# A change to a kernel

A Trainium2 kernel in raw Bass. Each change is traced through the code before it is run; then its result is given, and at the end why.

## The inputs

From the reference program:

~~~python
D_MODEL = 1024
BATCH = 1
SEQ = 1024
DEPTH = 2
GRID_W = 64
CTX_LEN = 256
HEAD_DIM = 64
ROPE_THETA = 10000.0
EPS = 1e-6
Q_BLOCK = 128
NEG_INF = -1e30
ATTN_SCALE = HEAD_DIM ** -0.5
A_HEADS = 8
A_KV_HEADS = 2
B_HEADS = 8
B_KV_HEADS = 2
B_WINDOW = 128
C_WIDTH = 512
C_CONV = 31
D_HEADS = 8
NA_KH = 8
NA_KW = 16
A_Q = A_HEADS * HEAD_DIM
A_KV = A_KV_HEADS * HEAD_DIM
B_Q = B_HEADS * HEAD_DIM
B_KV = B_KV_HEADS * HEAD_DIM
D_W = D_HEADS * HEAD_DIM
EVEN_WIDTHS = (A_Q, A_KV, A_KV, A_Q, B_Q, B_KV, B_KV, B_Q)
ODD_WIDTHS = (C_WIDTH, C_WIDTH, C_WIDTH, D_W, D_W, D_W, D_W)
EVEN_IN = sum(EVEN_WIDTHS)
ODD_IN = sum(ODD_WIDTHS)
EVEN_MIX = A_Q + B_Q
ODD_MIX = C_WIDTH + D_W
DEPTH_2 = 1
CHUNK = 64
N_MIXERS = 4
GLA_HEADS = 4
GLA_DK = (D_MODEL // 2) // GLA_HEADS
GLA_DV = D_MODEL // GLA_HEADS
GLA_GATE_RANK = 16
GLA_TAU = 16.0
GLA_IN = 2 * GLA_HEADS * GLA_DK + 2 * GLA_HEADS * GLA_DV + GLA_GATE_RANK
POOL_WINDOWS = (2, 4, 8, 16)
POOL_GROUPS = len(POOL_WINDOWS)
def setup_inputs(seed=0):
    out = dict(first_inputs(seed))
    for name, value in second_inputs(seed + 1).items():
        if name != "x":
            out[name + "_2"] = value
    return out
def setup_inputs(seed=0):
    import zlib
    import numpy as np
    out = dict(_drawn_inputs(seed))
    spreads = {}
    factors = {'mod_b': 3.976,
     'norm_g': 5.072,
     'a_q_gain': 8.0,
     'a_k_gain': 8.0,
     'b_sink': 8.0,
     'c_dw_b': 8.0,
     'c_ln_g': 7.54,
     'c_ln_b': 8.0,
     'd_rpb': 8.0,
     'ffn_norm_w_2': 4.266,
     'final_norm_w_2': 2.838,
     'gla_norm_w_2': 4.95,
     'ffn_conv_b_2': 4.321}
    for name, (base, spread) in spreads.items():
        noise = np.random.default_rng([zlib.crc32(name.encode()), seed]).standard_normal(out[name].shape)
        drawn = base * np.exp(spread * noise) if base else spread * noise
        out[name] = __import__('jax').numpy.asarray(drawn.astype(out[name].dtype))
    for name, factor in factors.items():
        out[name] = (out[name] * factor).astype(out[name].dtype)
    return out
~~~

## The kernel

This version passes the check below. Parts that the changes do not touch are left out, as marked.

~~~python
from contextlib import ExitStack
import concourse.bass as bass
from concourse import mybir
from concourse.alu_op_type import AluOpType as ALU
ACT = mybir.ActivationFunctionType
F32 = mybir.dt.float32
AX_X = mybir.AxisListType.X
P = 128
LAT, CTX, D = 1024, 256, 1024
TOK = LAT + CTX
KT = D // P
BANK = 512
SLOT = 3 * BANK
HEADS, DH, QT = 8, 64, LAT // P
# ... lines 15 to 33 left out
VEC = [("c", 16), ("mod_b", 48), ("norm_g", 16), ("q_gain", 1), ("k_gain", 1), ("sink", 8), ("conv_w", 4 * CONV),
       ("conv_b", 4), ("ln_g", 4), ("ln_b", 4), ("final_g", 8), ("mix_g", 8), ("ffn_g", 8), ("out_g", 8),
# ... lines 36 to 57 left out
def product_tiles():
    out = [("n0", "nrm", 0), ("mod0", "mod", 0)]
    for ph in ("evA", "evB"):
# ... lines 61 to 68 left out
    out += [("n1", "nrm", 0)]
# ... lines 70 to 73 left out
    out += [("n2", "nrm", 0), ("n3", "nrm", 0)]
# ... lines 75 to 78 left out
    out += [("n4", "nrm", 0)]
    out += [("n5", "nrm", 0)]
# ... lines 81 to 112 left out
def program(nc, wall, wdown, wglr, wgate2, vec, xl_in, xc_in, consts, ropes, bmask, dmask, rpb, out):
    with ExitStack() as ctx:
        def sb(name, shape):
            return ctx.enter_context(nc.sbuf_tensor(name, shape, F32))
        def sem(name):
            return ctx.enter_context(nc.semaphore(name))
        XL = sb("x_lat", [P, KT, LAT])
# ... lines 120 to 126 left out
        MA = sb("mod_scale", [P, 2, KT, 2])
# ... lines 128 to 135 left out
        ps = ctx.enter_context(nc.psum_tensor("ps", [P, 8 * BANK], F32))
# ... lines 137 to 145 left out
        def vcol(name, i=0, n=1):
            return V[:, VOFF[name] + i:VOFF[name] + i + n]
# ... lines 148 to 183 left out
        XFLAT = XL[:, :, :].rearrange("p k n -> p (k n)")
# ... lines 185 to 203 left out
        def NSQ(ph, k):
            return {"n0": SQ, "n1": SQ, "n2": area(14336, 2, LAT), "n3": area(22648, 2, LAT),
                    "n4": area(12288, 2, LAT), "n5": area(34816, 2, LAT)}[ph][:, k % 2, :]
        def NRS(ph):
            return {"n0": RS, "n1": RS, "n2": area(12288, LAT), "n3": area(17408, LAT), "n4": area(14336, LAT),
                    "n5": area(39936, LAT)}[ph]
# ... lines 210 to 248 left out
        w_mod = sem("mod_weights_used")
        late_in = [sem(f"mod_weights{m}_{m + 1}_and_late_weights_in") for m in (4, 6, 8)]
        down_in = [sem(f"mod_weights{m}_{m + 1}_and_down_weights_{x}_in")
                   for m, x in ((10, "a11_a12"), (12, "a21_a22"), (14, "rest"))]
        mod_in = late_in + down_in
        late_t = sem("late_mod_rows_summed")
        late_d = sem("late_mod_dve_step")
        ps_ready = sem("product_ready")
        ps_free = [sem(f"product_slot{i}_free") for i in range(2)]
        dve_done = sem("dve_step")
        act_done = sem("act_step")
        pool_done = sem("pool_step")
        first_loads = sem("vectors_and_constants_in")
        x_in = [sem(f"residual_pair{i}_in") for i in range(KT // 2)]
        rope_in = sem("rope_in")
        table_in = sem("bias_table_expanded")
        small_in = sem("gla_small_in")
        bmask_in = sem("band_mask_in")
        dmask_in = [sem(f"grid_mask_in{i}") for i in range(2)]
        bias_in = [[sem(f"bias_rows_in{i}_heads{2 * q}_{2 * q + 1}") for q in range(4)] for i in range(2)]
        bias_ready = sem("bias_ready")
        silu_c = sem("silu_c_ready")
        mod_ready = sem("modulation_ready")
        late_mod_read = sem("late_modulation_sums_read")
        rows_in_sbuf = sem("modulation_rows_in_sbuf")
        x_done = sem("residual_written")
        sq_ready = sem("squares_ready")
        sq_used = sem("squares_summed")
        ms_ready = sem("mean_square_ready")
        sd_ready = sem("root_ready")
        hn = sem("normed_ready")
        rs_small = sem("norm_reciprocals_ready")
        rs_wide = sem("norm_reciprocals_broadcast")
# ... lines 282 to 287 stand in the diff
        v_ready = sem("v_ready")
        outs = sem("outputs_written")
        raw_ready = sem("raw_evacuated")
        u_zero = sem("pads_zeroed")
        sig_ready = sem("sigmoid_ready")
        u_done = sem("conv_inputs_ready")
        conv_done = sem("conv_ready")
        ln_sub = sem("centred_ready")
        ln_mul = sem("ln_scaled")
        ln_act = sem("ln_silu_ready")
        mix_ready = sem("conv_mix_ready")
        v_used = sem("gla_value_weights_used")
        glr_ready = sem("glr_ready")
        zb_ready = sem("z_ready")
        sp_ready = sem("softplus_ready")
        gc_ready = sem("gate_sums_ready")
        ge_ready = sem("gate_exps_ready")
        kd_ready = sem("decayed_k_ready")
        kt_ready = sem("k_transposed")
        kt_free = sem("k_t_evacuated")
        kv_ready = sem("chunk_kv_ready")
        st_ready = sem("state_ready")
        o_ready = sem("chunk_out_ready")
        oe_ready = sem("gla_out_evacuated")
        gm_ready = sem("gla_mix_ready")
        p5_copied = sem("pair_fifth_product_copied")
        gates_ready = sem("gate_tiles_ready")
        gate_ctx = sem("gate_context_products_ready")
        gn_sq = sem("gla_head_squares_ready")
        gn_sum = sem("gla_head_squares_added")
        gn_ps = sem("gla_head_sums_ready")
        gn_ms = sem("gla_head_mean_square_ready")
        gn_sd = sem("gla_head_root_ready")
# ... lines 321 to 340 left out
        def tile(ph, kind, i=0):
            t = TINDEX[(ph, kind, i)]
            return t, slot(t)
        NORM_CTX = ("n0", "n1")
        X_BASE = {"n1": 0, "n2": 8, "n4": 16, "n5": 24}
        G_BASE = {"dk_ctx": 0, "cg_end": 10, "od_end": 24, "gla_end": 40}
        H_READY_OUT = 32
        RS_STEP = {"n1": 1, "n2": 2, "n4": 3, "n5": 4}
        SQU_BASE, b = {}, 0
        for name, n in [("n0", 7), ("n1", 6), ("ln", 3), ("n2", 6), ("n4", 6), ("n5", 6)]:
# ... lines 351 to 353 left out
        sq_order = [("n0", 8), ("evA", 5), ("n1", 8), ("ln", 4), ("n2", 8), ("n4", 8), ("n5", 8)]
# ... lines 355 to 358 left out
        ms_order = [("n0", 1), ("evA", 5), ("n1", 1), ("ln", 1), ("n2", 1), ("n4", 1), ("n5", 1)]
# ... lines 360 to 365 left out
        LOW = [XL[:, k, :] for k in range(KT)] + [area(SCR + 1024 * i, 1024) for i in range(6)]
# ... lines 367 to 522 left out
        def _(sp):
# ... lines 524 to 531 left out
            for g in range(NW):
                if g == MOD0 + 2:
                    sp.dma_start(ROPE, ropes).then_inc(rope_in, 16)
                if g == GBASE["evO"]:
# ... lines 536 to 541 left out
                    for m in range(KT):
                        if m < KT // 2:
                            sp.dma_start(XCv[:, 2 * m:2 * m + 2, :], xc_in[:, 2 * m:2 * m + 2, :]).then_inc(x_in[m], 16)
                            sp.dma_start(XL[:, 2 * m:2 * m + 2, :], xl_in[:, 2 * m:2 * m + 2, :]).then_inc(x_in[m], 16)
# ... lines 546 to 552 left out
                if g == GBASE["od"] + 2:
                    sp.wait_ge(hn, 2 * KT)
                    for k in range(0, KT, 2):
                        sp.dma_start(x_store[:, k:k + 2, :], XL[:, k:k + 2, :]).then_inc(x_saved, 16)
                if g == GBASE["odO"] + WSLOTS:
                    sp.wait_ge(x_saved, 16 * (KT // 2))
                    sp.wait_ge(d_mixed, QT)
                    for k in range(0, KT, 2):
                        sp.dma_start(XL[:, k:k + 2, :], x_store[:, k:k + 2, :]).then_inc(x_in[k // 2], 16)
                if g == GBASE["gla"] + 12:
                    sp.wait_ge(x_scaled, KT)
                    for k in range(0, KT, 2):
                        sp.dma_start(x_store[:, k:k + 2, :], XL[:, k:k + 2, :]).then_inc(x_saved, 16)
                if g == GBASE["glaO"] + 2:
                    sp.wait_ge(u_u3, PAIR0["glaR"] + 4)
                    sp.dma_start(XL[:, 0:2, :], x_store[:, 0:2, :]).then_inc(x_in[0], 16)
                if g == GBASE["glaO"] + 4:
                    for k in range(2, KT, 2):
                        sp.dma_start(XL[:, k:k + 2, :], x_store[:, k:k + 2, :]).then_inc(x_in[k // 2], 16)
# ... lines 572 to 576 left out
                if g in FIRST_X:
                    k = 2 * FIRST_X.index(g)
                    sp.dma_start(XL[:, k:k + 2, :], xl_in[:, k:k + 2, :]).then_inc(x_in[k // 2], 16)
                    sp.dma_start(XCv[:, k:k + 2, :], xc_in[:, k:k + 2, :]).then_inc(x_in[k // 2], 16)
                if g in (GBASE["up"], GBASE["up"] + 1, GBASE["up"] + 2, GBASE["up"] + 3):
                    k = 2 * (g - GBASE["up"])
                    sp.wait_ge(x_done, X_BASE["n4"] + k + 2)
                    sp.dma_start(x_store[:, k:k + 2, :], XL[:, k:k + 2, :]).then_inc(x_saved, 16)
# ... lines 585 to 589 left out
            def residual_back(k):
                sp.dma_start(XL[:, k:k + 2, :], x_store[:, k:k + 2, :]).then_inc(x_in[k // 2], 16)
# ... lines 592 to 595 left out
                    down_load(0, second, part)
            sp.wait_ge(u_u3, up_end)
            sp.wait_ge(x_saved, 24 * KT)
            for k in (0, 2):
                residual_back(k)
            sp.wait_ge(u_c12, up_end)
            sp.wait_ge(w_sums, 4 * up_end)
            for second in range(2):
                if second:
                    sp.wait_ge(fc_ready, UP_T)
                down_load(0, second, 2)
            for p in range(1, KT // 2):
                q = d0 + p
                if p == 1:
                    sp.wait_ge(fm_ready, UP_T // 2)
                    sp.wait_ge(down_in[0], 64)
                else:
                    sp.wait_ge(u_c11, q)
                    sp.wait_ge(w_sums, 4 * q)
                for part in range(2):
                    down_load(p, 0, part)
                if p == 1:
                    sp.wait_ge(down_in[1], 64)
                else:
                    sp.wait_ge(u_u3, q)
                for part in range(2):
                    down_load(p, 1, part)
                if p == 1:
                    sp.wait_ge(u_u3, q)
                    sp.wait_ge(w_sums, 4 * q)
                    for k in (4, 6):
                        residual_back(k)
# ... lines 628 to 635 stand in the diff
        def _(pool):
            def gate_weight_sums(ph):
                for j in range(2):
                    q = PAIR0[ph] + j
                    a1, a2 = [W[:, ring_of(even_weight(ph, f"g{2 * j + x}")) % WSLOTS] for x in range(2)]
                    for x in range(2):
                        r = ring_of(even_weight(ph, f"g{2 * j + x}"))
                        pool.wait_ge(w_in[r % WSLOTS], 16 * (r // WSLOTS + 1))
                    if j:
                        pool.wait_ge(u_u3, q)
                    pool.tensor_tensor(EV_S1, a2[:, 0:4, :], a2[:, 4:8, :], ALU.add).then_inc(w_sums, 1)
                    pool.tensor_tensor(EV_S3, a1[:, 0:4, :], a2[:, 0:4, :], ALU.subtract).then_inc(w_sums, 1)
                    pool.wait_ge(w_sums, 4 * q + 1)
                    if j:
                        pool.wait_ge(u_c12, q)
                    pool.tensor_tensor(EV_S24, EV_S1, a1[:, 0:4, :], ALU.subtract).then_inc(w_sums, 1)
                    pool.wait_ge(w_sums, 4 * q + 3)
                    pool.wait_ge(u_u2, q + 1)
                    pool.tensor_tensor(EV_S24, a1[:, 4:8, :], EV_S24, ALU.subtract).then_inc(w_sums, 1)
            pool.wait_ge(hn, KT)
            gate_weight_sums("evA")
            pool.wait_ge(soft["A"]["exped"], 1)
            src = bass.AP(rpb.tensor, RPB_AT(0, 0), [[31, HEADS * RPB_ROWS], [-1, GRID], [1, GRID]])
            pool.dma_start(expanded.rearrange("h r q k -> (h r) q k"), src).then_inc(table_in, 16)
            def prob_sums(at):
                for n, (g, j) in enumerate(at["items"]):
                    if j == 0:
                        continue
                    pool.wait_ge(at["exped"], n + 1)
                    ring = at["ring"]
                    total = at["sums"][g % 2]
                    if j == 1:
# ... lines 668 to 798 left out
                for x in range(2):
                    r = ring_of(g + x)
                    pool.wait_ge(w_in[r % WSLOTS], 16 * (r // WSLOTS + 1))
                if j == 0:
                    pool.wait_ge(gm_ready, 8)
                else:
                    pool.wait_ge(u_u3, q)
                pool.tensor_tensor(S1, a2[:, 0:4, :], a2[:, 4:8, :], ALU.add).then_inc(w_sums, 1)
                pool.tensor_tensor(S3, a1[:, 0:4, :], a2[:, 0:4, :], ALU.subtract).then_inc(w_sums, 1)
                if j:
                    pool.wait_ge(u_c12, q)
                pool.wait_ge(w_sums, 4 * q + 1)
                pool.tensor_tensor(S24, S1, a1[:, 0:4, :], ALU.subtract).then_inc(w_sums, 1)
                pool.wait_ge(w_sums, 4 * q + 3)
                pool.wait_ge(u_u2, q + 1)
                pool.tensor_tensor(S24, a1[:, 4:8, :], S24, ALU.subtract).then_inc(w_sums, 1)
            for p in range(KT // 2):
                q = PAIR0["down"] + p
                a11, a12, a21, a22 = DOWN_A[p > 0]
                pool.wait_ge(down_in[1], 32 * (p + 2))
                if p == 0:
                    pool.wait_ge(fc_ready, UP_T - 2)
                else:
                    pool.wait_ge(u_u2, q)
                pool.tensor_tensor(DOWN_S1, a21, a22, ALU.add).then_inc(w_sums, 1)
                pool.wait_ge(down_in[0], 32 * (p + 2))
                pool.wait_ge(w_sums, 4 * q + 1)
                pool.tensor_tensor(a21, a11, a21, ALU.subtract).then_inc(w_sums, 1)
                if p == 0:
                    pool.wait_ge(fc_ready, UP_T)
                pool.tensor_tensor(DOWN_S2, DOWN_S1, a11, ALU.subtract).then_inc(w_sums, 1)
                pool.wait_ge(w_sums, 4 * q + 3)
# ... lines 831 to 836 stand in the diff
                if t >= 2:
                    pe.wait_ge(ps_free[t % 2], t // 2)
            def wait_weight(g):
                pe.wait_ge(w_in[ring_of(g) % WSLOTS], 16 * (ring_of(g) // WSLOTS + 1))
            def product(key, g, rhs, chunks, k_ready=None):
                t, o = tile(*key)
                wait_weight(g)
                wait_slot(t)
                for k in range(KT):
                    if k_ready:
                        pe.wait_ge(*k_ready(k))
                    for c, n in chunks:
                        mm = pe.matmul(ps[:, o + c:o + c + n], W[:, ring_of(g) % WSLOTS, k, :], rhs(k, c, n),
                                       start=(k == 0), stop=(k == KT - 1))
                mm.then_inc(ps_ready, 1)
            def block_product(bank, weights, tokens, start):
                for k in range(4):
                    mm = pe.matmul(ps[:, bank * BANK:(bank + 1) * BANK], weights[:, k, :], tokens[:, k, :],
                                   start=(start and k == 0), stop=(k == 3), skip_group_check=True)
                return mm
            full = ((0, 512), (512, 512), (LAT, CTX))
            lat = ((0, 512), (512, 512))
            def hrow(k, c, n):
                return H[:, k, c:c + n]
            def first_norm_sums():
                t, o = tile("n0", "nrm")
                wait_slot(t)
                pe.wait_ge(sq_used, SQU_BASE["n0"] + KT - 1)
                for c, n in full:
                    mm = pe.matmul(ps[:, o + c:o + c + n], ONES, NRS("n0")[:, c:c + n], start=True, stop=True)
                mm.then_inc(ps_ready, 1)
            def token_sums(col, sums, last, blocks, used, used_at, ready, ready_at):
                for src, s, v, at in ((sums, used, used_at, col), (last, ready, ready_at, col + 32)):
                    pe.wait_ge(s, v)
                    for b in range(blocks):
                        mm = pe.matmul(ps[:, at + 2 * b:at + 2 * b + P], src[:, b * P:(b + 1) * P], ONES,
                                       start=True, stop=True)
                return mm
            def keep_warm(at, n):
                for _ in range(n):
                    pe.matmul(ps[:, at:at + 3 * P], ONES, CST[:, 0:3 * P], start=True, stop=True)
            def over_partitions(o, r, blocks):
                for b in range(blocks):
                    mm = pe.transpose(ps[:, o + b * P:o + (b + 1) * P], RT[:, r + b:r + b + 1].to_broadcast([P, P]), IDENT)
                return mm
            def norm_sums(ph):
                t, o = tile(ph, "nrm")
                wait_slot(t)
                blocks = (TOK if ph in NORM_CTX else LAT) // P
                keep_warm(4 * BANK, {"n1": 2, "n2": 3, "n4": 3, "n5": 0}[ph])
                mm = token_sums(o + TOK, NRS(ph), NSQ(ph, KT - 1), blocks, sq_used, SQU_BASE[ph] + KT - 2, sq_ready,
                                SQ_BASE[ph] + KT)
                if ph == "n2":
                    mm = token_sums(o + TOK + 64, NRS("n3"), NSQ("n3", KT - 1), blocks, fsq_used, KT - 2, fsq_ready, KT)
                mm.then_inc(ps_ready, 1)
                pe.wait_ge(rs_small, RS_STEP[ph])
                if ph == "n2":
                    t3, o3 = tile("n3", "nrm")
                    wait_slot(t3)
                    over_partitions(o3, 8, blocks).then_inc(ps_ready, 1)
                over_partitions(o, 0, blocks).then_inc(rs_wide, 1)
                keep_warm(OB, {"n1": 4, "n2": 1, "n4": 2, "n5": 0}[ph])
            def group_sums(ph, i, mat, parts, chunks, o, sqs):
                for j in range(parts):
                    for c, n in chunks:
                        mm = pe.matmul(ps[:, o + c:o + c + n], mat, sqs(j)[:, c:c + n], start=(j == 0), stop=(j == parts - 1))
                return mm
            pe.wait_ge(first_loads, 32)
            pe.wait_ge(silu_c, 2)
            t, o = tile("mod0", "mod")
            def row_sums(q):
                if q == 0:
                    pe.wait_ge(dve_done, 3)
                pe.wait_ge(rows_in_sbuf, q + 1)
                for m in range(4 * q, 4 * q + 4):
                    mm = pe.matmul(ps[:, OB + 2 * m:OB + 2 * m + 2], MROW[:, m * P:(m + 1) * P], ROW_SUM, start=True, stop=True)
                return mm
            for m in range(MOD0):
                if m == MOD0 // 2:
                    first_norm_sums()
                weights, landed = mod_weights(m)
                pe.wait_ge(*landed)
                for k in range(KT):
                    r = slice(32 * (k % 4), 32 * (k % 4) + 32)
                    mm = pe.matmul(mod_rows(m)[r, :], SC32[:, k, :], weights[:, k, :], start=(k < 4), stop=(k >= 4))
                mm.then_inc(w_mod, 1)
                if m >= MOD0 - 3:
                    row_sums(m - (MOD0 - 3))
                    keep_warm(3 * BANK, 1)
            row_sums(MOD0 // 4 - 1).then_inc(ps_ready, 1)
            keep_warm(3 * BANK, 3)
            n_late = [0]
            def late_modulation(i0, n):
                if n_late[0]:
                    pe.wait_ge(late_mod_read, n_late[0])
                n_late[0] += 1
                for i in range(n):
# ... lines 934 to 982 left out
            def even_half(ph, first):
# ... lines 984 to 990 left out
                for m, name in enumerate(("q0", "q1", "q2", "q3", "k")):
                    if first or m:
                        product((ph, "qk", m), even_weight(ph, name), hrow, full,
                                (lambda k: (h_ready, k + 1)) if first and m == 0 else None)
# ... lines 995 to 1049 left out
            def grid_attention(t_next):
# ... lines 1051 to 1081 left out
                def values(u):
# ... lines 1083 to 1088 left out
                    tiles = d_tiles(qt)
                    for i in range(tiles):
                        kt = d_keys(qt, i)
                        for a in range(2):
                            h = 2 * j + a
                            mm = pe.matmul(ps[64 * a:64 * a + 64, o:o + P], DV[:, kt, h * DH:(h + 1) * DH],
                                           DPT[:, u % 2, (tiles * a + i) * P:(tiles * a + i + 1) * P],
                                           start=(j == 0 and i == 0), stop=(i == tiles - 1), skip_group_check=True)
# ... lines 1097 to 1248 left out
            for x, kind in enumerate(("cgl", "cv")):
                product(("od", kind, 0), g0 + x, hrow, lat, None if x else (lambda k: (h_ready, 8 + k + 1)))
# ... lines 1251 to 1332 left out
            output_pairs("odO", TINDEX[("n2", "nrm", 0)])
# ... lines 1334 to 1386 left out
            for k in range(KT):
                pe.wait_ge(h_ready, 16 + k + 1)
# ... lines 1389 to 1565 left out
            output_pairs("glaO", TINDEX[("n4", "nrm", 0)])
            norm_sums("n4")
            g0 = GBASE["up"]
            for m in range(2):
                wait_weight(g0 + m)
                for k in range(KT):
                    if m == 0:
                        pe.wait_ge(h_ready, 24 + k + 1)
# ... lines 1574 to 1583 left out
            for j in range(UP_PAIRS):
# ... lines 1585 to 1590 left out
                if j == 0:
                    pe.wait_ge(ps_free[1], TINDEX[("n4", "nrm", 0)] // 2 + 1)
# ... lines 1593 to 1669 left out
            norm_sums("n5")
        @block.scalar
        def _(act):
# ... lines 1673 to 1682 left out
            def squares(ph):
                for k in range(KT):
# ... lines 1685 to 1690 left out
                    dst = NSQ(ph, k) if k else NRS(ph)
                    if ph in NORM_CTX:
                        act.activation(dst[:, LAT:TOK], XCv[:, k, :], ACT.Square)
                    act.activation(dst[:, 0:LAT], XL[:, k, :], ACT.Square).then_inc(sq_ready, 1)
                    if ph == "n2":
                        if k >= 3:
                            act.wait_ge(fsq_used, k - 2)
                        act.activation(NSQ("n3", k) if k else NRS("n3"), XL[:, k, :], ACT.Square, scale=vcol("final_g", k))\
# ... lines 1699 to 1702 left out
            def modulate(layer, base):
                for k in range(KT):
                    act.wait_ge(hn, base + k + 1)
                    act.activation(H[:, k, LAT:TOK], H[:, k, LAT:TOK], ACT.Identity, bias=MOD[:, layer, k, 1:2],
                                   scale=MA[:, layer, k, 1:2])
                    act.activation(H[:, k, 0:LAT], H[:, k, 0:LAT], ACT.Identity, bias=MOD[:, layer, k, 0:1],
                                   scale=MA[:, layer, k, 0:1]).then_inc(h_ready, 1)
            act.wait_ge(first_loads, 32)
            c_vectors = vcol("c", 0, 16).rearrange("p (k a) -> p k a", a=2)
# ... lines 1712 to 1715 left out
            for q in range(MOD0 // 4):
                if q == MOD0 // 4 - 2:
                    root("n0", 0, NRS("n0"))
                act.wait_ge(w_mod, 4 * q + 4)
                act.activation(MROW[:, 4 * q * P:4 * (q + 1) * P], mod_rows(4 * q, 4), ACT.Copy).then_inc(rows_in_sbuf, 1)
            act.wait_ge(mod_ready, 1)
            modulate(0, 0)
            def even_half(ph, first):
                for m in range(5):
                    t, o = ready(ph, "qk", m)
                    if first:
                        if m >= 2:
                            act.wait_ge(ps_ready, TINDEX[(ph, "ssq", m - 2)] + 1)
                        act.activation(QK[:, m, :], ps[:, o:o + TOK], ACT.Copy)
# ... lines 1730 to 1734 left out
                    else:
                        act.activation(QK[:, m, :], ps[:, o:o + TOK], ACT.Copy,
                                       scale=scale_q if m < 4 else 1.0).then_inc(ps_free[t % 2], 1)
                        act.wait_ge(ps_free[t % 2], t // 2 + 1)
                        act.nop().then_inc(raw_ready, 1)
                for i in range(TOK // P):
# ... lines 1741 to 1743 left out
                    act.activation(VE[:, i, :], ps[:, o:o + P], ACT.Copy).then_inc(ps_free[t % 2], 1)
# ... lines 1745 to 1748 left out
                for j in range(2):
# ... lines 1750 to 1754 left out
                    act.activation(first_gate[:, 0:512], b0, ACT.Copy).then_inc(u_copied, 1)
# ... lines 1756 to 1762 left out
                    act.activation(first_gate[:, 512:LAT], b0, ACT.Copy).then_inc(u_copied, 1)
                    act.activation(second_gate[:, 512:LAT], b2, ACT.Copy).then_inc(p5_copied, 1)
                    act.wait_ge(u_u3, q + 1)
                    act.activation(second_gate[:, 0:512], b1, ACT.Copy).then_inc(u_copied, 1)
# ... lines 1767 to 1770 left out
            def grid_attention():
# ... lines 1772 to 1778 left out
                def copy(u, c):
                    tg = 4 * u + c
                    tiles = d_chunk_tiles(u // (HEADS // 2), c)
                    first, n = tiles[0] * P, len(tiles) * P
# ... lines 1783 to 1785 left out
                    act.activation(DPT[:, u % 2, first:first + n], ps[:, D_TB[tg % 2]:D_TB[tg % 2] + n], ACT.Copy)\
# ... lines 1787 to 1796 left out
            def soft_attention(at):
                ring, items = at["ring"], at["items"]
                for st, behind in zip(at["plan"] + [{}], [{}] + at["plan"]):
                    if "F" in st:
# ... lines 1801 to 1809 left out
                        act.activation(ring[n % len(ring)], ps[:, o:o + 2 * BANK], ACT.Copy).then_inc(at["filled"], 1)
# ... lines 1811 to 1831 left out
            def finish(kind, x):
                if kind == "conv":
                    act.activation(x, x, ACT.Sigmoid).then_inc(sig_ready, 1)
                elif kind == "dq":
                    act.activation(x, x, ACT.Copy, scale=scale_q).then_inc(g_ready, 1)
                else:
                    act.activation(x, x, ACT.Silu).then_inc(g_ready, 1)
            for q in range(PAIR0["od"], PAIR0["od"] + OD_PAIRS):
# ... lines 1840 to 1845 left out
                act.activation(first[:, 0:512], ps[:, b[0]:b[0] + BANK], ACT.Copy).then_inc(u_copied, 1)
# ... lines 1847 to 1850 left out
                act.activation(first[:, 512:LAT], ps[:, b[0]:b[0] + BANK], ACT.Copy).then_inc(u_copied, 1)
# ... lines 1852 to 1854 left out
                act.activation(second[:, 0:512], ps[:, b[0]:b[0] + BANK], ACT.Copy).then_inc(u_copied, 1)
                if kind == "dk":
                    act.wait_ge(d_ctx, (j - 3) + 1)
                    i = 2 * (j - 3)
                    act.activation(DK[:, i:i + 2, LAT:TOK], ps[:, b[1]:b[1] + BANK].rearrange("p (a n) -> p a n", a=2), ACT.Copy)\
# ... lines 1860 to 1863 left out
            def evac(key, dst, n, func=ACT.Copy, scale=1.0):
                t, o = ready(*key)
                act.activation(dst, ps[:, o:o + n], func, scale=scale).then_inc(ps_free[t % 2], 1)
# ... lines 1867 to 1870 left out
            for i in range(TOK // P):
# ... lines 1872 to 1879 left out
                if i == 5:
                    for j in range(4):
                        act.wait_ge(ln_mul, j + 1)
                        act.activation(U[:, j, PAD:PAD + LAT], U[:, j, PAD:PAD + LAT], ACT.Silu, bias=vcol("ln_b", j),
                                       scale=vcol("ln_g", j)).then_inc(ln_act, 1)
# ... lines 1885 to 1888 left out
            t, o = tile("n2", "nrm")
            act.wait_ge(rs_wide, RS_STEP["n2"])
            act.activation(NRS("n2"), ps[:, o:o + LAT], ACT.Copy).then_inc(ps_free[t % 2], 1)
            t, _ = ready("gla", "glr")
            act.activation(GLR[0:16, :], ps[0:16, GLR_PS:GLR_PS + LAT], ACT.Copy).then_inc(ps_free[t % 2], 1)
            act.wait_ge(ps_free[t % 2], t // 2 + 1)
            act.nop().then_inc(glr_ready, 1)
            def keys_back(h):
                act.wait_ge(kt_ready, h + 1)
                act.activation(GKT[:, h, :], ps[:, TB:TB + LAT], ACT.Copy, scale=128 ** -0.5).then_inc(kt_free, 1)
            def kq_parts(j):
# ... lines 1900 to 1902 left out
                for x, (s, dst) in enumerate(((u_c11, first[:, 0:512]), (u_u2, first[:, 512:LAT]), (u_u3, second[:, 0:512]))):
                    act.wait_ge(s, q + 1)
                    act.activation(dst, ps[:, b0:b0 + BANK], ACT.Copy).then_inc(u_copied, 1)
# ... lines 1906 to 1909 left out
            def gate_chain(m):
                act.wait_ge(zb_ready, m + 1)
                link(act.activation(S01[:, 1, :], S01[:, 0, :], ACT.Abs))
                link(act.activation(S01[:, 1, :], S01[:, 1, :], ACT.Exp, scale=-1.0))
                act.activation(S01[:, 1, :], S01[:, 1, :], ACT.Ln, bias=1.0).then_inc(sp_ready, 1)
                act.wait_ge(gc_ready, m + 1)
                act.activation(DEC[:, m, :], S01[:, 0, :].rearrange("p (c s) -> p c s", s=CHUNK)[:, :, CHUNK - 1], ACT.Exp,
                               scale=1.0 / 16)
                act.activation(S01[:, 1, :], S01[:, 1, :], ACT.Exp, scale=1.0 / 16).then_inc(ge_ready, 1)
# ... lines 1919 to 1936 left out
            def r_first_sum(p):
                act.wait_ge(u_c11, PAIR0["glaR"] + p + 1)
                act.activation(GR[:, 2 * p, 0:512], R_B0, ACT.Copy).then_inc(u_copied, 1)
            def r_second_sum(p):
                act.wait_ge(u_u2, PAIR0["glaR"] + p + 1)
                act.activation(GR[:, 2 * p, 512:LAT], R_B0, ACT.Copy).then_inc(u_copied, 1)
                act.activation(GR[:, 2 * p + 1, 512:LAT], R_B2, ACT.Copy).then_inc(p5_copied, 1)
            def r_fourth_product(p):
                act.wait_ge(u_u3, PAIR0["glaR"] + p + 1)
                act.activation(GR[:, 2 * p + 1, 0:512], R_B1, ACT.Copy).then_inc(u_copied, 1)
# ... lines 1947 to 1953 left out
            for blk in range(NBLK):
# ... lines 1955 to 1969 left out
                act.activation(gla_o(h)[:, :, q * 256:(q + 1) * 256],
                               ps[:, O_PS + (blk % 2) * BANK:O_PS + (blk % 2 + 1) * BANK].rearrange("p (a s) -> p a s", a=2), ACT.Copy)\
# ... lines 1972 to 1977 left out
            squares("n4")
            root("n4", 0, RT[:, 0:8])
            def scaled(m, src):
                i = up_ffn(m)
                if m >= 4:
                    act.wait_ge(fm_ready, m // 2 - 1)
                act.activation(FACC[:, m % 4, :], src, ACT.Identity, bias=vcol("ffn_b", i), scale=vcol("ffn_w", 3 * i + 2))\
                   .then_inc(fa_ready, 1)
            def gate_silu(m, convs):
                act.wait_ge(fc_ready, convs)
                act.activation(FACC[:, m % 4, :], FACC[:, m % 4, :], ACT.Silu).then_inc(fs_ready, 1)
            for m in range(2):
                act.wait_ge(up_ready, m + 1)
                scaled(m, ps[:, UP_FIRST[m]:UP_FIRST[m] + LAT])
            for j in range(UP_PAIRS):
                i, q = j + 1, PAIR0["up"] + j
                b0 = pair_banks(q)[0] * BANK
                act.wait_ge(u_c11, q + 1)
                if j >= 2:
                    act.wait_ge(fc_ready, 2 * (i - 2) + 2)
                act.activation(C_FIRST[j % 2][:, 0:512], ps[:, b0:b0 + BANK], ACT.Copy).then_inc(u_copied, 1)
                gate_silu(2 * i - 2, 2 * i if j else 1)
                act.wait_ge(u_u2, q + 1)
                act.activation(C_FIRST[j % 2][:, 512:1024], ps[:, b0:b0 + BANK], ACT.Copy).then_inc(u_copied, 1)
                act.wait_ge(u_u3, q + 1)
                if j:
                    act.wait_ge(fc_ready, 2 * i - 1)
                act.activation(C_SECOND[:, 0:512], ps[:, b0:b0 + BANK], ACT.Copy).then_inc(u_copied, 1)
                act.wait_ge(c2_read, 2 * q + 2)
                scaled(2 * i + 1, C_SECOND)
                act.wait_ge(c12_read, q + 1)
                scaled(2 * i, C_FIRST[j % 2])
            gate_silu(UP_T - 2, UP_T)
            act.wait_ge(u_u2, PAIR0["down"] + KT // 2)
# ... lines 2012 to 2017 stand in the diff
            def link(ins):
                count[0] += 1
                ins.then_inc(dve_done, 1)
                dve.wait_ge(dve_done, count[0])
            def ready(ph, kind, i=0):
                t, o = tile(ph, kind, i)
                dve.wait_ge(ps_ready, t + 1)
                return t, o
            def mean_square(name, i, o, t, rs, width, n):
                dve.tensor_scalar(rs, ps[:, o:o + width], 1.0 / n, EPS, ALU.mult, ALU.add).then_inc(ps_free[t % 2], 1)
                dve.wait_ge(ps_free[t % 2], t // 2 + 1)
                dve.engine_nop().then_inc(ms_ready, 1)
                dve.wait_ge(sd_ready, MS_BASE[name] + i + 1)
                link(dve.reciprocal(rs, rs))
            def add_squares(ph, k):
                if k == 0 or (k == KT - 1 and ph != "n0"):
                    return
                w = TOK if ph in NORM_CTX else LAT
                dve.wait_ge(sq_ready, SQ_BASE[ph] + k + 1)
                if k >= 2:
                    dve.wait_ge(sq_used, SQU_BASE[ph] + k - 1)
                dve.tensor_tensor(NRS(ph)[:, 0:w], NRS(ph)[:, 0:w], NSQ(ph, k)[:, 0:w], ALU.add).then_inc(sq_used, 1)
                if ph == "n2":
                    dve.wait_ge(fsq_ready, k + 1)
                    if k >= 2:
                        dve.wait_ge(fsq_used, k - 1)
                    dve.tensor_tensor(NRS("n3"), NRS("n3"), NSQ("n3", k), ALU.add).then_inc(fsq_used, 1)
            def input_sums(h11, h12, h21, h22, sums, done):
                t1, t2, t3, t4 = sums
                dve.tensor_tensor(t1, h12, h11, ALU.subtract).then_inc(h_sums, 1)
                dve.wait_ge(h_sums, done + 1)
                dve.tensor_tensor(t2, h22, t1, ALU.subtract).then_inc(h_sums, 1)
                dve.wait_ge(h_sums, done + 2)
                dve.tensor_tensor(t4, h21, t2, ALU.subtract).then_inc(h_sums, 1)
                dve.tensor_tensor(t3, h22, h12, ALU.subtract).then_inc(h_sums, 1)
            def first_norm():
                t, o = ready("n0", "nrm")
                rs = NRS("n0")
                mean_square("n0", 0, o, t, rs, TOK, D)
                for k in range(KT):
                    if k == 1:
                        first_modulation()
                    dve.tensor_tensor(H[:, k, LAT:TOK], XCv[:, k, :], rs[:, LAT:TOK], ALU.mult)
                    dve.tensor_tensor(H[:, k, 0:LAT], XL[:, k, :], rs[:, 0:LAT], ALU.mult).then_inc(hn, 1)
                dve.wait_ge(hn, KT)
            def token_reciprocals(ph):
                t, o = ready(ph, "nrm")
                n = (TOK if ph in NORM_CTX else LAT) // P
                r = RT[:, 0:n]
                def sums(col):
                    return ps[:, col:col + 2 * n].rearrange("p (b d) -> p b d", d=2)[:, :, 0]
                link(dve.tensor_copy(r, sums(o + TOK)))
                link(dve.tensor_tensor(r, sums(o + TOK + 32), r, ALU.add))
                link(dve.tensor_scalar(r, r, 1.0 / D, EPS, ALU.mult, ALU.add))
                if ph == "n2":
                    r3 = RT[:, 8:16]
                    link(dve.tensor_copy(r3, sums(o + TOK + 64)))
                    link(dve.tensor_tensor(r3, sums(o + TOK + 96), r3, ALU.add))
                    link(dve.tensor_scalar(r3, r3, 1.0 / D, None, ALU.mult))
                    link(dve.scalar_tensor_tensor(r3, r, EPS, r3, ALU.mult, ALU.add))
                    r = RT[:, 0:16]
                dve.engine_nop().then_inc(ms_ready, 1)
                dve.wait_ge(sd_ready, MS_BASE[ph] + 1)
                dve.reciprocal(r, r).then_inc(rs_small, 1)
            def norm(ph, gain=None, dst=None):
                token_reciprocals(ph)
# ... lines 2084 to 2090 stand in the diff
                    else:
                        dve.scalar_tensor_tensor(dst(k), XL[:, k, :], vcol(gain, k), rs, ALU.mult, ALU.mult).then_inc(h_ready, 1)
# ... lines 2093 to 2099 stand in the diff
                token_reciprocals("n2")
                t, o = ready("n3", "nrm")
                for k in range(KT):
                    dve.scalar_tensor_tensor(HG[:, k, :], XL[:, k, :], GAIN23[:, k:k + 1], ps[:, o:o + LAT], ALU.mult, ALU.mult)\
                       .then_inc(h_ready, 1)
                dve.wait_ge(h_ready, 16 + KT)
                dve.engine_nop().then_inc(ps_free[t % 2], 1)
                input_sums(*KQ_IN, KQ_T, SUMS0["gla"])
                t, o = tile("n2", "nrm")
                dve.wait_ge(ps_free[t % 2], t // 2 + 1)
                for k in range(KT):
                    dve.scalar_tensor_tensor(XL[:, k, :], XL[:, k, :], vcol("final_g", k), NRS("n2"), ALU.mult, ALU.mult)\
                       .then_inc(x_scaled, 1)
                dve.wait_ge(x_scaled, KT)
            def kq_first_block_12(j):
                q = PAIR0["gla"] + j
                first = kq_pair(j)[0]
                b2 = pair_banks(q)[2] * BANK
                dve.wait_ge(u_c12, q + 1)
                dve.wait_ge(u_copied, 3 * q + 2)
                dve.tensor_tensor(first[:, 512:LAT], ps[:, b2:b2 + BANK], first[:, 512:LAT], ALU.add).then_inc(c12_read, 1)
            def kq_sums(j):
                q = PAIR0["gla"] + j
                first, second = kq_pair(j)
                b0, b1, b2, b3 = [ps[:, x * BANK:(x + 1) * BANK] for x in pair_banks(q)]
                dve.wait_ge(u_copied, 3 * q + 1)
                dve.tensor_tensor(first[:, 0:512], b1, first[:, 0:512], ALU.add).then_inc(c11_read, 1)
                if j % 2:
                    kq_first_block_12(j - 1)
                dve.wait_ge(u_copied, 3 * q + 3)
                dve.tensor_tensor(second[:, 512:LAT], b2, second[:, 0:512], ALU.add).then_inc(c2_read, 1)
                dve.wait_ge(c2_read, 2 * q + 1)
                dve.tensor_tensor(second[:, 0:512], second[:, 0:512], b3, ALU.add).then_inc(c2_read, 1)
            def finish_mod(layer, n, src):
                mb = vcol("mod_b", 24 * layer, n).unsqueeze(2).to_broadcast([P, n, 2])
                link(dve.tensor_tensor(MOD[:, layer, 0:n, :], src, mb, ALU.add))
                ng = vcol("norm_g", 8 * layer, 8).unsqueeze(2).to_broadcast([P, KT, 2])
# ... lines 2137 to 2144 left out
            link(dve.tensor_scalar(GQ[:, :], vcol("q_gain"), scale_q, None, ALU.mult))
# ... lines 2146 to 2184 left out
            def late_gate_rows(i):
                dve.wait_ge(w_mod, MOD0 + i + 2)
                dve.tensor_tensor(MOD[:, 0, MOD0 + i:MOD0 + i + 2, :],
                                  ps[:, TB:TB + 8].rearrange("p (m a d) -> p m a d", a=2, d=2)[:, :, :, 0],
                                  vcol("mod_b", MOD0 + i, 2).unsqueeze(2).to_broadcast([P, 2, 2]), ALU.add)\
                   .then_inc(late_mod_read, 1)
            def even_half(ph, first):
                if first:
                    dve.wait_ge(rope_in, 16)
                def qknorm(m):
# ... lines 2195 to 2197 left out
                    gain = GQ[:, 0:1] if m < 4 else vcol("k_gain")
# ... lines 2199 to 2211 left out
                if first:
                    dve.wait_ge(h_ready, KT)
# ... lines 2214 to 2235 left out
            def grid_attention():
                dve.wait_ge(x_saved, 16 * (KT // 2))
                def copy(u, c):
                    tg = 4 * u + c
                    tiles = d_chunk_tiles(u // (HEADS // 2), c)
                    first, n = tiles[0] * P, len(tiles) * P
# ... lines 2242 to 2287 left out
            link(dve.tensor_scalar(NSINK[:, :], vcol("sink", 0, 8), -1.0, None, ALU.mult))
# ... lines 2289 to 2380 left out
            def residual_pairs(ph, gated, next_norm):
                def add_block(tile_no, c, bank, signal):
                    x = XL[:, tile_no, c:c + BANK]
# ... lines 2384 to 2424 left out
            def residual(ph, gated, next_norm):
                if ph == "evO":
                    late_rows(8, 3)
                for m in range(2 if ph in PAIR0 else KT):
# ... lines 2429 to 2435 left out
                    if gated is None:
                        dve.tensor_tensor(XL[:, m, :], ps[:, o:o + LAT], XL[:, m, :], ALU.add).then_inc(ps_free[t % 2], 1)
                    else:
# ... lines 2439 to 2441 left out
                        dve.scalar_tensor_tensor(XL[:, m, :], ps[:, o:o + LAT], MOD[:, gated, 16 + m, 0:1], XL[:, m, :],
# ... lines 2443 to 2465 left out
            dve.wait_ge(h_ready, 16)
# ... lines 2467 to 2473 left out
            def conv_steps(n):
                for _ in range(n):
# ... lines 2476 to 2481 left out
                    if k == 0:
# ... lines 2483 to 2485 left out
                        link(dve.tensor_scalar(acc, U[:, j, 0:LAT], V[:, w:w + 1], vcol("conv_b", j), ALU.mult, ALU.add))
# ... lines 2487 to 2542 left out
            for m in range(4):
# ... lines 2544 to 2546 left out
                link(dve.tensor_scalar(S01[:, 0, :], ps[:, o:o + LAT], vcol("gate_b", m), None, ALU.add))
# ... lines 2548 to 2577 left out
            def head_scale(h, j):
                dve.wait_ge(gn_rs, 4 * h + 4)
                x = gla_o(h)[:, j, :]
                link(dve.scalar_tensor_tensor(x, x, vcol("gla_g", 2 * h + j), S01[:, 1, :], ALU.mult, ALU.mult))
# ... lines 2582 to 2646 left out
            residual("glaO", None, "n4")
            norm("n4", "ffn_g", lambda k: HG[:, k, :])
            dve.wait_ge(x_saved, 24 * KT)
            input_sums(HG[:, 0:4, 0:512], HG[:, 0:4, 512:LAT], HG[:, 4:8, 0:512], HG[:, 4:8, 512:LAT], (T1, T2, T3, T4), SUMS0["up"])
            def conv(m, src, done):
                i = up_ffn(m)
                dve.wait_ge(fa_ready, done)
                link(dve.scalar_tensor_tensor(FACC[:, m % 4, 1:LAT], src[:, 0:LAT - 1], vcol("ffn_w", 3 * i + 1),
                                              FACC[:, m % 4, 1:LAT], ALU.mult, ALU.add))
                dve.scalar_tensor_tensor(FACC[:, m % 4, 2:LAT], src[:, 0:LAT - 2], vcol("ffn_w", 3 * i),
# ... lines 2657 to 2687 left out
            def add_half(tile_no, c, bank):
                x = XL[:, tile_no, c:c + BANK]
# ... lines 2690 to 2698 left out
            for p in range(KT // 2):
# ... lines 2700 to 2715 left out
                if p == KT // 2 - 1:
                    for k in range(KT - 2):
                        add_squares("n5", k)
# ... lines 2719 to 2731 left out
            add_squares("n5", KT - 2)
            down_first_block_12(PAIR0["down"] + KT // 2 - 1)
            norm("n5", "out_g", lambda k: XL[:, k, :])
def kernel(**inputs):
# ... lines 2736 to 2739 left out
    def tiles(w):
# ... lines 2741 to 2752 left out
    od = tiles(x["od_w_in"][0])
    cv, cgl, cg, dq, dk, dv, dg = (od[4 * i:4 * i + 4] for i in range(7))
    gla = tiles(x["gla_w_in_2"][0][:, :3072])
    up = tiles(x["ffn_w_up_2"][0])
    mod0, evb = tiles(x["mod_w"][0]), tiles(ev["b"])
    wall = np.concatenate([
        mod0[:MOD0], tiles(ev["a"]), evb[:6],
        np.concatenate([evb[6:, None], mod0[MOD0:].reshape(4, 2, P, D)], axis=1).reshape(-1, P, D),
        np.concatenate([tiles(x["ev_w_out"][0])[:, None], tiles(x["mod_w"][1]).reshape(KT, 3, P, D)], axis=1).reshape(-1, P, D),
        np.stack([t for pair in zip(cgl, cv) for t in pair]), dv, cg, dq, dk, dg, tiles(x["od_w_out"][0]),
        gla[4:8], gla[8:16], gla[0:4], gla[16:24], tiles(x["gla_w_out_2"][0]),
        np.stack([t for pair in zip(up[:DOWN_K], up[DOWN_K:]) for t in pair])])
    wdown = tiles(x["ffn_w_down_2"][0])
# ... lines 2766 to 2814 left out
~~~

## The check

Each version is built for the chip and then run in the instruction-level simulator with its race detector on. The run must end, and the outputs must be finite and agree with the reference within bounds. A version can fail by a data race, a semaphore race, a deadlock, NaN or inf, wrong values, a read of memory that it has not written, or a refusal by the build. The simulator fills memory that was never written with NaN and refuses most reads of bytes that still belong to an earlier tile.

## Change 1, to the kernel above

~~~diff
--- before.py
+++ after.py
@@ -282,6 +282,7 @@
         fsq_ready = sem("gained_squares_ready")
         fsq_used = sem("gained_squares_summed")
         x_scaled = sem("residual_normed")
+        out_gained = sem("last_tiles_gained_and_reciprocals_in_sbuf")
         h_ready = sem("h_ready")
         qk_done = sem("qk_ready")
         g_ready = sem("act_tiles_ready")
@@ -628,8 +629,11 @@
                 sp.wait_ge(u_c12, q)
                 for second in range(2):
                     down_load(p, second, 2)
-            for k in range(KT):
-                sp.wait_ge(h_ready, H_READY_OUT + k + 1)
+            for k in (0, 1, 2, 6, 3, 4, 7, 5):
+                if k < KT - 2:
+                    sp.wait_ge(h_ready, H_READY_OUT + k + 1)
+                else:
+                    sp.wait_ge(x_scaled, 8 + k - KT + 3)
                 sp.dma_start(out[:, k, :], XL[:, k, :]).then_inc(outs, 16)
             sp.wait_ge(outs, 16 * KT)
         @block.gpsimd
@@ -831,6 +835,9 @@
                 if p:
                     pool.wait_ge(u_c12, q)
                 pool.tensor_tensor(DOWN_S4, a12, DOWN_S2, ALU.subtract).then_inc(w_sums, 1)
+            for k in (6, 7):
+                pool.wait_ge(out_gained, k - 4)
+                pool.tensor_tensor(XL[:, k, :], XL[:, k, :], NRS("n5"), ALU.mult).then_inc(x_scaled, 1)
         @block.tensor
         def _(pe):
             def wait_slot(t):
@@ -2012,6 +2019,11 @@
             act.wait_ge(w_sums, 4 * (PAIR0["down"] + KT // 2))
             squares("n5")
             root("n5", 0, RT[:, 0:8])
+            act.activation(XL[:, 6, :], XL[:, 6, :], ACT.Copy, scale=vcol("out_g", 6)).then_inc(out_gained, 1)
+            t, o = tile("n5", "nrm")
+            act.wait_ge(rs_wide, RS_STEP["n5"])
+            act.activation(NRS("n5"), ps[:, o:o + LAT], ACT.Copy).then_inc(out_gained, 1)
+            act.activation(XL[:, 7, :], XL[:, 7, :], ACT.Copy, scale=vcol("out_g", 7)).then_inc(out_gained, 1)
         @block.vector
         def _(dve):
             count = [0]
@@ -2084,7 +2096,8 @@
                 t, o = tile(ph, "nrm")
                 rs = ps[:, o:o + LAT]
                 dve.wait_ge(rs_wide, RS_STEP[ph])
-                for k in range(KT):
+                tiles = KT - 2 if ph == "n5" else KT
+                for k in range(tiles):
                     if ph in NORM_CTX:
                         dve.tensor_tensor(H[:, k, LAT:TOK], ps[:, o + LAT:o + TOK], XCv[:, k, :], ALU.mult)
                         dve.tensor_tensor(H[:, k, 0:LAT], rs, XL[:, k, :], ALU.mult).then_inc(hn, 1)
@@ -2093,7 +2106,7 @@
                 if ph in NORM_CTX:
                     dve.wait_ge(hn, 2 * KT)
                 else:
-                    dve.wait_ge(h_ready, {"n4": 24, "n5": 32}[ph] + KT)
+                    dve.wait_ge(h_ready, {"n4": 24, "n5": 32}[ph] + tiles)
                 dve.engine_nop().then_inc(ps_free[t % 2], 1)
             def two_norms():
                 link(dve.tensor_tensor(GAIN23, vcol("final_g", 0, 8), vcol("mix_g", 0, 8), ALU.mult))
~~~

### Trace

1. The hunks, in order.
- Hunk 1 declares the semaphore `out_gained`.
- Hunk 2 (SP) reorders the output stores to 0, 1, 2, 6, 3, 4, 7, 5. Tiles 0 to 5 wait on `h_ready`, tiles 6 and 7 on `x_scaled`.
- Hunk 3 (Pool) adds two in-place multiplies of `XL[:, 6]` and `XL[:, 7]` by `NRS("n5")`. They wait on `out_gained` and increment `x_scaled`.
- Hunk 4 (ACT) adds three Copy activations after `root("n5", ...)`: gain on `XL[:, 6]`, a copy of `ps[:, o:o + LAT]` into `NRS("n5")`, gain on `XL[:, 7]`. Each increments `out_gained`.
- Hunk 5 (DVE `norm`) cuts the loop to 6 tiles for "n5".
- Hunk 6 (DVE `norm`) waits for `h_ready` at 32 + `tiles`.

2. Counts of `out_gained` and `x_scaled`. ACT brings `out_gained` to 1 (gain on tile 6), 2 (copy into `NRS`), 3 (gain on tile 7). The Trainium skill, "PSUM — Partial Sum Buffer", states that the ScalarE queue is strict FIFO and that an increment attached to an engine instruction fires on its completion. Pool waits for `k - 4`: 2 for tile 6, 3 for tile 7, which cover the gain and the copy. `x_scaled` stands at 8 after `two_norms` (KT increments, then `dve.wait_ge(x_scaled, KT)`). Pool takes it to 9 and 10. SP waits for `8 + k - KT + 3`: 9 for k = 6, 10 for k = 7. The values match. The earlier waits for `x_scaled >= 8` lie far upstream of the Pool increments, and no other increment is printed.

3. Counts of `h_ready`. `H_READY_OUT = 32`. DVE now gives 33 to 38 for k = 0 to 5. SP waits 33, 34, 35, then 36, 37, 38 for k = 0, 1, 2, 3, 4, 5; all are reached. DVE's closing wait is 32 + 6 = 38, reached. Eight stores give `outs` = 128. For "n4" and "n1" `tiles` stays KT. No cycle appears: ACT waits `rs_wide >= 4`, which PE posts after `rs_small >= 4`, which DVE posts after `sd_ready` from `root`, issued before the new ACT lines. A hang is excluded by these counts.

4. Operands. Pool reads and writes SBUF only (`XL`, `area(39936, LAT)`), shapes [128, 1024]. ACT Copy with a pointer scale: the printed Copy calls use `scale=scale_q` or constants, while pointer scales appear with Identity, Square and Silu. The Trainium skill, "ScalarE activation tables: per-element evaluation and per-set limits", says scale may be an immediate or a per-partition pointer whichever table is read, and notes that Copy gets special operand handling in the back end without saying what. A refusal is not shown by the printed lines; it stays a small open risk.

5. The gain on `XL[:, 6]` against earlier accesses. `squares("n5")` read it on the same engine: `act.activation(dst[:, 0:LAT], XL[:, k, :], ACT.Square).then_inc(sq_ready, 1)`. Is the overwrite ordered? The body of `root` is left out. DVE's matching lines are `dve.engine_nop().then_inc(ms_ready, 1)` then `dve.wait_ge(sd_ready, ...)`, so the root follows `ms_ready`. That follows `ready(ph, "nrm")`, which follows PE's `token_sums` with its wait on `sq_ready` at `SQ_BASE + KT`. All eight squares have therefore completed before the root, and before both gains. The DVE residual writes precede the squares by waits in lines left out.

6. The copy into `NRS("n5")`. Earlier readers are DVE's `add_squares` and PE's `token_sums`. PE waited on `sq_used` at `SQU_BASE + 6`, the last add. Its matmuls precede `over_partitions(o, 0, blocks).then_inc(rs_wide, 1)`, and matmuls complete in program order per the same PSUM page. ACT's `act.wait_ge(rs_wide, RS_STEP["n5"])` closes this. All 1024 columns are rewritten, and Pool reads them after `out_gained >= 2`.

7. The PSUM side of that copy. `t, o = tile("n5", "nrm")` is the same call on both engines. With `SLOT = 3 * BANK`, `ps[:, o:o + 1024]` spans two banks over all 128 partitions. ACT:
`act.wait_ge(rs_wide, 4)`, then reads `ps[:, o:o + LAT]`.
DVE in `norm`: `rs = ps[:, o:o + LAT]`, `dve.wait_ge(rs_wide, RS_STEP[ph])`, then six times `scalar_tensor_tensor(dst(k), XL[:, k, :], vcol(gain, k), rs, ...)`.
Both are released by the same increment of `rs_wide` to 4. Does any line order them? DVE waits on nothing from ACT between `rs_wide` and the loop; `out_gained` is waited on by Pool only. ACT does not wait on `h_ready` or `ps_free`. DVE's trip k = 0 starts at once and trips up to k = 5 keep reading both banks; ACT's copy starts at the same moment, since its preceding gain was issued while PE was still waiting on `rs_small`. The two reads overlap in the same banks and all four quadrants.

8. Is read against read harmless? The Trainium skill, "PSUM — Partial Sum Buffer", states that any two engines on one bank × quadrant at once raise `PSUM_COLLISION`, a ScalarE read with a VectorE read included, and that colliding readers mostly get wrong data. The "n2" case in the passing code differs: ACT copies the "n2" slot while DVE in `two_norms` reads the "n3" slot, a separate tile, and DVE then reads `NRS("n2")` from SBUF after `ps_free`. Here both engines read one slot. This is an unordered bank conflict on every schedule.

9. Remaining places. DVE's `ps_free` increment no longer covers ACT's read of the slot, but "n5" is the last tile and `keep_warm(OB, 0)` issues nothing, so no PE write follows. The stores of tiles 6 and 7 wait on Pool's completion increments. The values are (x · gain) · reciprocal as before, in fp32. The two Pool instructions touch different tiles and only share a read of `NRS`.

10. Forecast. Counts, SBUF ordering and values hold. The pointer scale on Copy would be met first, at build, but no printed line shows it refused. The certain fault is step 7: ACT's copy and DVE's six multiplies read the same two PSUM banks with nothing between them. The passing code has pairs such as `u_copied` waits that keep ACT and DVE apart on banks. The version is expected to fail as a data race by PSUM bank conflict; it passes only if the detector ignores read-read pairs on a bank.

Verdict before the run: it fails with a data race (chance of passing: 30 in 100).

### Result

The version failed with a data race.

~~~text
PsumBankConflict: PSUM bank conflict (core 0): Activation READ(ps) and the earlier DVE READ(ps) both use PSUM bank 0, partitions 0-31, and nothing orders them: the earlier instruction is DVE instruction #2048 and engine Activation is only synchronized with DVE instructions through #2042.
Prior Instruction I-15727 : DVE TensorScalarPtr out=[dt.float32@x_lat_set+5120:[[8192, 128], [1, 1024]]] in=[dt.float32@x_lat_set+5120:[[8192, 128], [1, 1024]], dt.float32@vectors_set+255:[[446, 128], [1, 1]], dt.float32@ps_set:[[4096, 128], [1, 1024]]] op0=AluOpType.mult reverse0=False op1=AluOpType.mult reverse1=False apply_transpose=False is_tensor_scalar_addr=False is_scalar_tensor_tensor=True is_tensor_tensor_scan=False negate_second_output=False  update:S[h_ready]++1
Current Instruction I-11480 : ACT Activation wait:S[norm_reciprocals_broadcast]>=4 out=[dt.float32@arena_set+39936:[[41728, 128], [1, 1024]]] in=[dt.float32@ps_set:[[4096, 128], [1, 1024]], 0, 1, 0] func=ActivationFunctionType.Copy  update:S[last_tiles_gained_and_reciprocals_in_sbuf]++1
~~~

## Trying a fix

Step 7 found it: the ACT Activation waiting `norm_reciprocals_broadcast` >= 4 is the `NRS("n5")` copy; DVE #2048, updating `h_ready`, is one of the six multiplies, while ACT knows DVE only through #2042. DVE must wait for that copy; delaying ACT instead would hold back Pool.

~~~diff
--- before.py
+++ after.py
@@ -2098,4 +2098,6 @@
                 dve.wait_ge(rs_wide, RS_STEP[ph])
                 tiles = KT - 2 if ph == "n5" else KT
+                if ph == "n5":
+                    dve.wait_ge(out_gained, 2)
                 for k in range(tiles):
                     if ph in NORM_CTX:
~~~

`out_gained` reaches 2 when the ACT copy completes, so all six DVE reads of both banks follow it. ACT's third increment follows the two counted ones. The copy needs only `rs_wide`, which PE posts without help from this DVE loop, so no cycle arises. Pool only touches SBUF. The remaining risk is a hidden conflict on `XL[:, 7, :]` or in left-out lines, since the first run stopped before the last gain; it looks small. Chance of passing: 91 in 100.

The patched version passed the check.

The run confirms that the wait for `out_gained` >= 2 ends the conflict and that no other fault shows in the simulator; the patched version was not run on a chip. The patch cures the fault and keeps the whole change. It gives up the overlap of ACT's copy with DVE's first multiply, while Pool's work can still overlap DVE's. No printed line shows a second place to mend.

## Why change 1 failed

The deciding rule comes from the Trainium skill, "PSUM — Partial Sum Buffer": two engines may not use one bank and quadrant at once, read against read included. In the original kernel's printed lines only DVE reads this slot while it holds the "n5" norm tile, so no wait between readers was needed. A chip is exposed too: where such reads overlap in time, that page reports `PSUM_COLLISION`, status 1004 and mostly wrong read data (not run on a chip).

The trace in hindsight. Steps 7 and 8 decided it, and their finding that nothing orders the two readers holds. Step 7 goes too far in saying that ACT's copy starts at the same moment as DVE's loop: the gain on tile 6 runs before the copy on ACT, and no printed line shows that it has ended when `rs_wide` reaches 4. The message reports a missing order, not an overlap at a given time. The counts recount as given: `x_scaled` 9 and 10, `h_ready` 33 to 38, `outs` 128. Two doubts are settled for this check: the detector does flag read-read pairs on a bank, and the Copy with `scale=vcol("out_g", 6)` builds, since the patched version keeps it. In the patched version DVE's `ps_free` increment, which step 9 found not to cover ACT's read, does follow it. Step 5 rested on the left-out body of `root` and on left-out waits in `squares`. Step 6 took `sq_used` at `SQU_BASE + 6` as the last add, which rests on left-out lines that build `SQU_BASE`.

To carry over. When a change gives a second engine an access to a PSUM slot that another engine already uses, check which banks and quadrants each access covers and whether a wait orders the two. A shared wait on the producer's semaphore does not order the two engines that wait on it, and even two reads conflict if they use the same quadrant of one bank at once.
